# A change to a kernel

A Trainium2 kernel in Tile. Each change is traced through the code before it is run; then its result is given, and at the end why.

## The inputs

From the reference program:

~~~python
D_MODEL = 1024
BATCH = 1
SEQ = 512
DEPTH = 1
N_META = 16
D_FF = 2816
RET_HEADS = 4
RET_DK = 256
RET_DV = 512
RET_CHUNK = 128
ATT_HEADS = 8
ATT_DH = 128
IDX_HEADS = 8
IDX_DH = 64
TOPK_MAX = 256
DSA_QBLOCK = 32
ROPE_THETA = 10000.0
EPS = 1e-6
RET_QK = RET_HEADS * RET_DK
RET_V = RET_HEADS * RET_DV
ATT_W = ATT_HEADS * ATT_DH
IDX_Q = IDX_HEADS * IDX_DH
IN_SPLITS = (RET_QK, RET_QK, RET_V, RET_V, ATT_W, ATT_W, ATT_W, IDX_Q, IDX_DH, IDX_HEADS, D_MODEL, D_MODEL)
D_IN = sum(IN_SPLITS)
kernel_name = 'hybrid_retention_dsa_macaron'
_drawn_inputs = setup_inputs
def setup_inputs(seed: int = 0) -> dict:
    key = jax.random.key(seed)
    ks = jax.random.split(key, 16)
    f32 = jnp.float32
    def dense(k, fan_in, fan_out):
        return jax.random.normal(k, (DEPTH, fan_in, fan_out), f32) * fan_in ** -0.5
    def gain(k, shape):
        return 1.0 + 0.02 * jax.random.normal(k, shape, f32)
    return {
        'x': jax.random.normal(ks[0], (BATCH, SEQ, D_MODEL), f32),
        'meta_tokens': jax.random.normal(ks[1], (N_META, D_MODEL), f32),
        'ffn1_norm': gain(ks[2], (DEPTH, D_MODEL)),
        'ffn1_w_gate': dense(ks[3], D_MODEL, D_FF),
        'ffn1_w_up': dense(ks[4], D_MODEL, D_FF),
        'ffn1_w_down': dense(ks[5], D_FF, D_MODEL),
        'mix_norm': gain(ks[6], (DEPTH, D_MODEL)),
        'w_in': dense(ks[7], D_MODEL, D_IN),
        'w_ret_out': dense(ks[8], RET_V, D_MODEL),
        'w_att_out': dense(ks[9], ATT_W, D_MODEL),
        'w_mix_out': dense(ks[10], D_MODEL, D_MODEL),
        'ffn2_norm': gain(ks[11], (DEPTH, D_MODEL)),
        'ffn2_w_gate': dense(ks[12], D_MODEL, D_FF),
        'ffn2_w_up': dense(ks[13], D_MODEL, D_FF),
        'ffn2_w_down': dense(ks[14], D_FF, D_MODEL),
        'final_norm': gain(ks[15], (D_MODEL,)),
    }
def setup_inputs(seed=0):
    import zlib
    import numpy as np
    out = dict(_drawn_inputs(seed))
    spreads = {}
    factors = {'ffn1_norm': 5.001, 'mix_norm': 3.563, 'ffn2_norm': 7.467, 'final_norm': 2.86}
    for name, (base, spread) in spreads.items():
        noise = np.random.default_rng([zlib.crc32(name.encode()), seed]).standard_normal(out[name].shape)
        drawn = base * np.exp(spread * noise) if base else spread * noise
        out[name] = __import__('jax').numpy.asarray(drawn.astype(out[name].dtype))
    for name, factor in factors.items():
        out[name] = (out[name] * factor).astype(out[name].dtype)
    return out
~~~

## The kernel

This version passes the check below. Parts that the changes do not touch are left out, as marked.

~~~python
import math
from contextlib import ExitStack
import numpy as np
import concourse.bass as bass
import concourse.tile as tile
from concourse import mybir
from concourse.masks import make_identity
from concourse._compat import with_exitstack
F32 = mybir.dt.float32
F32R = mybir.dt.float32r
AF = mybir.ActivationFunctionType
ALU = mybir.AluOpType
PSUM = bass.MemoryType.PSUM
DRAM = bass.MemoryType.DRAM
P = 128
D = 1024
KD = D // P
S = 512
NM = 16
T = S + NM
TX = 576
WPAD = 64
# ... lines 23 to 27 left out
DK = 256
# ... lines 29 to 37 left out
OFF_RQ, OFF_RK, OFF_RV, OFF_RG = 0, 1024, 2048, 4096
OFF_AQ, OFF_AK, OFF_AV = 6144, 7168, 8192
OFF_IQ, OFF_IK, OFF_GR, OFF_GA = 9216, 9728, 9800, 10824
# ... lines 41 to 43 left out
def _constants():
    pos = np.arange(T, dtype=np.float32)
    rope = np.zeros((3, 2, P, T), np.float32)
    for i, d in enumerate((64, 128, 256)):
# ... lines 48 to 51 left out
        cos = np.tile(np.cos(ang), (reps, 1))
        sin = np.tile(np.sin(ang), (reps, 1))
        if d < 256:
            sign = np.where((np.arange(P) % d) < d // 2, -1.0, 1.0)
            sin = sin * sign[:, None]
        rope[i, 0] = cos.astype(np.float32)
        rope[i, 1] = sin.astype(np.float32)
# ... lines 59 to 68 left out
def kernel_body(ctx: ExitStack, tc: tile.TileContext, x, meta, g1, wg1, wu1, wd1, gm,
# ... lines 70 to 73 left out
    wg1, wu1, wd1, w_in = wg1[0], wu1[0], wd1[0], w_in[0]
    w_ro, w_ao, w_mo = w_ro[0], w_ao[0], w_mo[0]
    wg2, wu2, wd2 = wg2[0], wu2[0], wd2[0]
    ctx.enter_context(tc.manual_schedule(engines={mybir.EngineType.PE}))
    def pool(name, bufs=1, space=None, side=None):
        kw = {} if space is None else {"space": space}
        if side is not None:
            kw["side"] = side
        return tc.tile_pool(name=name, bufs=bufs, reuse_waits="tile", **kw)
    cpool = ctx.enter_context(tc.tile_pool(name="cpool", bufs=1))
    xpool = ctx.enter_context(tc.tile_pool(name="xpool", bufs=1))
    wpool = ctx.enter_context(tc.tile_pool(name="wpool", bufs=2))
    dpool = ctx.enter_context(tc.tile_pool(name="dpool", bufs=1, space=DRAM))
# ... lines 87 to 95 left out
    def split(src, hi, lo, eng=nc.vector):
        nc.scalar.activation(hi, src, AF.Copy)
        eng.tensor_tensor(lo, src, hi.bitcast(F32), ALU.subtract)
    def split_gain(src, gain, hi, lo):
        ins = nc.scalar.activation(hi, src, AF.Identity, scale=gain)
# ... lines 101 to 103 left out
    def load_w(src, nk, n):
        raw = wpool.tile([P, 2048], F32, tag="raw", name="raw", bufs=2)
# ... lines 106 to 116 left out
    def mm3(outs, w, xs, nk, first=True, last=True, onto=False):
# ... lines 118 to 124 left out
    class Cols:
        def __init__(self, src, c0, n, nk=KD, step=2):
            self.src, self.c0, self.n, self.nk, self.step = src, c0, n, nk, step
            self.at, self.raw = 0, None
        def next_at(self, i):
            self.at = i
        def next(self):
            i = self.at
            self.at += 1
            j = i % self.step
            if j == 0:
                n = min(self.step, self.n - i) * P
                c = self.c0 + i * P
                self.raw = load_w(self.src[: self.nk * P, c : c + n], self.nk, n)
            return split_w(self.raw[:, :, j * P : (j + 1) * P])
    xs_now = {}
    def new_x(k, at=0):
# ... lines 142 to 147 left out
    REAL = slice(NM, T)
# ... lines 149 to 153 left out
    tp = {}
    def tmp():
        if tp.get("make"):
            return tp["make"]()
        return tp["pool"].tile([P, T], F32, tag="tmp", name="tmp", bufs=tp["bufs"])
# ... lines 159 to 165 left out
    def rstd_of(col, n, dim, dst, sp, psum, tail):
# ... lines 167 to 181 left out
        ps = psum()
        for c0 in range(0, n, S):
            cs = slice(c0, min(c0 + S, n))
# ... lines 185 to 188 left out
    def wide(n):
        return -(-n // 64) * 64
    def add_square(h, ssum, first, tpool, n=T, bufs=2, eng=nc.gpsimd):
# ... lines 192 to 201 left out
    vst = dpool.tile([6, P, 4, 4, P], F32, name="vst")
    vd = dpool.tile([6, 2, P, P], F32, name="vd")
    fq = dpool.tile([P, 4, S], F32, name="fq")
    fs = dpool.tile([P, 4, S], F32, name="fs")
    fk = dpool.tile([2, P, T], F32, name="fk")
    gd = dpool.tile([2 * KD, P, S], F32, name="gd")
    def gap(p, n):
        nc.gpsimd.memset(p.tile([P, n], F32, tag=f"gap{n}", name="gap"), 0.0)
# ... lines 210 to 216 left out
    def steps_through(steps):
# ... lines 218 to 221 left out
        def upper(i):
            if i < len(steps):
                v = steps[i][1]()
                n, c = v.shape[1:]
                at = (*steps[i], w_at[0])[3]
# ... lines 227 to 244 left out
    class Sevens:
# ... lines 246 to 251 left out
        def room(self, name):
            return self.rooms.tile([P, 4, self.th], F32, tag=name, name=name, bufs=2)
        def token_sums(self, p):
            self.tt = [p.tile([P, 2, 4, self.width], F32R, tag=f"t{c}", name=f"t{c}") for c in "hl"]
# ... lines 256 to 308 left out
        def seven(self, src_w, f, take, soon=False):
# ... lines 310 to 318 left out
            def pre2():
                raw = d["raw"]
# ... lines 321 to 323 left out
            def pre3():
                raw, s = d["raw"], d["s"]
# ... lines 326 to 359 left out
        def pair_steps(self, f, soon):
            d, th = {}, self.th
            def take_gate(i, ps, other):
                if i == 0:
                    d["g"], d["st"] = self.room("g"), self.room("st")
                g, st = d["g"], d["st"]
                if other is not None:
                    nc.vector.tensor_tensor(g[:, i], ps[:, :th], other, ALU.add)
                if i == 1:
                    self.behind.append(lambda: nc.scalar.activation(st[:, 0:2], g[:, 0:2], AF.Silu))
                elif i == 2:
                    self.behind.append(lambda: nc.scalar.activation(st[:, 2], ps[:, :th], AF.Silu))
                elif i == 3:
                    nc.scalar.activation(st[:, 3], g[:, 3], AF.Silu)
            def take_up(i, ps, other):
                if i == 0:
                    d["u"] = self.room("g")
                u, st = d["u"], d["st"]
                tiles = u.rearrange("p (a b) t -> p a (b t)", a=2)
                if other is not None:
                    nc.vector.tensor_tensor(u[:, i], ps[:, :th], other, ALU.add)
# ... lines 381 to 386 left out
                    nc.vector.tensor_tensor(u[:, 2], ps[:, :th], st[:, 2], ALU.mult)
                    self.hidden(f, tiles[:, 1], (1,))()
                else:
                    nc.scalar.activation(u[:, 2], ps[:, :th], AF.Copy)
# ... lines 391 to 402 stand in the diff
        st_pool = sts.enter_context(pool("st"))
        banks = sts.enter_context(pool("stps", 4, PSUM))
        mm_pools, mm_count = [gps, gps], [0]
        def pair_tile(name):
            i = mm_count[0]
            mm_count[0] += 1
# ... lines 409 to 415 stand in the diff
        def gains_in(i, n):
# ... lines 417 to 423 stand in the diff
        idle = st_pool.tile([P, 512], F32R, tag="idle", name="idle")
        nc.vector.memset(idle.bitcast(F32), 1.0)
        half = (slice(0, D // 2), slice(D // 2, D))
        xt = [st_pool.tile([n, D], F32, tag=f"xt{b}", name=f"xt{b}") for b, (_, n) in enumerate(bounds)]
        def load_x(b, cs):
            t0, n = bounds[b]
            if b == 0:
                nc.scalar.dma_start(xt[0][:NM, cs], meta[:, cs])
                nc.sync.dma_start(xt[0][NM:, cs], x[0 : P - NM, cs])
            else:
                nc.sync.dma_start(xt[b][:, cs], x[t0 - NM : t0 - NM + n, cs])
        def load_first(raw, i, ks):
            src = wg1[:, i * P : (i + 1) * P].rearrange("(k p) c -> p k c", p=P)
            nc.sync.dma_start(raw[:, ks], src[:, ks])
        first_raw = [wpool.tile([P, 2048], F32, tag="raw", name="raw", bufs=2)[:, : KD * P]
                     .rearrange("p (k c) -> p k c", k=KD) for _ in range(2)]
        lo, hi = slice(0, 4), slice(4, 8)
        for cs, ks in zip(half, (lo, hi)):
            for b in range(2):
                load_x(b, cs)
            load_first(first_raw[0], 0, ks)
        load_first(first_raw[1], 1, slice(0, KD))
        for b in range(2, 5):
            load_x(b, slice(0, D))
# ... lines 448 to 460 left out
        def taken(t, i):
            ps, hs, w, ks = t
            xh, xl = xs(ks[i])
            split_gain(ps[:, i * w : (i + 1) * w], gains[:, 0, ks[i] : ks[i] + 1], xh[:, hs], xl[:, hs])
        def kept(t, on_act):
            ps, hs, w, ks = t
            n = len(ks)
            k = slice(ks[0] % 4, ks[-1] % 4 + 1, 2) if n > 1 else slice(ks[0] % 4, ks[0] % 4 + 1)
            dst = hT4[ks[0] // 4][:, k, hs]
# ... lines 470 to 474 left out
        def new_w():
            return [wpool.tile([P, 1024 + WPAD], F32R, tag=n, name=n, bufs=3)[:, w_at[0] : w_at[0] + 1024]
                    .rearrange("p (k c) -> p k c", k=KD) for n in ("whi", "wlo")]
        def gate_part(i, h, ks, which=(0, 1, 2)):
            o, sl = halves(pss[i], CUT0)[0][h]
            w = first_ws[i]
            for k in ks:
                xh, xl = xs(k)
                for j in which:
                    a, m = ((w[0], xh), (w[0], xl), (w[1], xh))[j]
                    nc.tensor.matmul(o, a[:, k, :], m[:, sl], start=k == 0 and j == 0, stop=k == KD - 1 and j == 2)
        def square(b):
# ... lines 487 to 493 stand in the diff
        with tc.manual_schedule(engines={mybir.EngineType.PE, mybir.EngineType.Activation, mybir.EngineType.DVE}):
            pss = [pair_tile("psg"), pair_tile("psg")]
            keep_busy(10)
# ... lines 497 to 501 left out
            def weights(i, ks):
                split(first_raw[i][:, ks], first_ws[i][0][:, ks], first_ws[i][1][:, ks])
            first = [turned(0, (0, 2)), turned(0, (1, 3))]
            taken(first[0], 0)
            taken(first[1], 0)
# ... lines 507 to 510 left out
            first += [turned(0, (4, 6)), turned(0, (5, 7))]
            gate_part(0, 0, (0, 1), (2,))
            taken(first[0], 1)
            taken(first[1], 1)
# ... lines 515 to 518 left out
            taken(first[2], 0)
# ... lines 520 to 579 left out
        tp.update(pool=nrms.enter_context(pool("nrm", 1, side="right")), bufs=3)
        with tc.manual_schedule(engines=BUSY):
# ... lines 582 to 590 left out
            raw = load_w(wg1[:, 2 * P : 4 * P], KD, 2 * P)
# ... lines 592 to 608 left out
            raw = load_w(wu1[:, 2 * P : 4 * P], KD, 2 * P)
# ... lines 610 to 626 left out
        def down(f0, nf, taken_by):
            raws = {}
            steps = []
# ... lines 630 to 654 left out
        steps = down(0, 4, keep_sums)
# ... lines 656 to 661 left out
        n_busy = len(steps)
        steps += down(groups[-1], 6, leave_tokens)
        dv = {}
        first, second = slice(0, 2 * P), slice(2 * P, 4 * P)
# ... lines 666 to 675 left out
        def room(name):
            return dv["pool"].tile([P, 1024], F32, tag="rm", name=name, bufs=4)
        def place(tag):
            return dv["pool"].tile([P, 4, S], F32, tag=tag, name=tag)
        def out_tile():
            return dv["pool"].tile([P, T], F32, tag="ev", name="ev", bufs=2)
# ... lines 682 to 685 left out
        def normed_out(i):
            ps, r = early_ps[i], R2[:, early[i][1]]
            if i > 6:
                t = out_tile()
                nc.vector.tensor_tensor(t, ps, r, ALU.mult)
                nc.gpsimd.dma_start(fk[i - 7], t)
                return
            t = dv["q"][:, i, :NL] if i < 4 else dv["s"][:, i - 4, :]
            nc.vector.tensor_tensor(t, ps, r, ALU.mult)
            if i == 3:
                nc.gpsimd.dma_start(fq[:, :, :NL], dv["q"][:, :, :NL])
            if i > 3:
                nc.gpsimd.dma_start(fs[:, i - 4, :], t)
# ... lines 699 to 711 left out
        def split_xn(ks, sl):
            for k in ks:
                split(hT[k][:, sl], *(t[:, sl] for t in xs(k)))
        def early_step(i):
            c0, sl = early[i]
# ... lines 717 to 742 left out
        def beside_3():
            for i in range(3):
                normed_out(i)
            units[0].load("21")
        def beside_4():
            normed_out(3)
            with_norm(range(4))
        def beside_5():
            normed_out(4)
            with_norm(range(4, 8))
            for j in range(2):
                nc.gpsimd.tensor_copy(xlast[:, 4 * j : 4 * j + 4, :NM], hT4[j][:, :, S:])
            add_ts(1, bq[1, 2], bq[1, 1])
            units[0].load("22")
        def beside_6():
            normed_out(5)
# ... lines 759 to 761 left out
        def beside_7():
            normed_out(6)
            add_ts(4, bq[2, 1], ts[2])
            add_ts(3, bq[2, 2], bq[1, 2])
            split_ts(3)
        def beside_8():
            for k in range(KD):
                new_x(k, XO)
# ... lines 770 to 776 stand in the diff
        class Values:
            PRODUCTS = [("11", "B11", "X"), ("12", "B21", "Z"), ("s2", "T2", "X"), ("s1", "T1", "Y"),
                        ("21", "T3", "X"), ("12", "B22", "Y"), ("22", "T4", "X")]
            def __init__(self, u, c0):
                self.u, self.c0, self.q, self.d = u, c0, {}, {}
            def load(self, n):
                r0, c0 = (int(n[1]) - 1) * 4 * P, self.c0 + (int(n[0]) - 1) * S
                t = self.q[n] = place(f"w{n}")
                for j in (0, 2):
                    rows = slice(r0 + j * P, r0 + (j + 2) * P)
                    nc.sync.dma_start(t[:, j : j + 2], w_in[rows, c0 : c0 + S].rearrange("(k p) c -> p k c", p=P))
            def sums(self, n, j):
# ... lines 789 to 792 left out
                if n == 1:
                    nc.vector.tensor_tensor(s1_, a21, a22, ALU.add)
                    nc.vector.tensor_tensor(s2_, s1_, a11, ALU.subtract)
                elif n == 3:
                    nc.vector.tensor_tensor(a21, a11, a21, ALU.subtract)
                else:
                    nc.vector.tensor_tensor(a12, a12, s2_, ALU.subtract)
            def tokens(self, name, k, t):
                if name[0] == "T":
# ... lines 802 to 827 left out
            def steps(self, nxt, beside):
# ... lines 829 to 831 left out
                def step(i):
                    n, name, bank_ = self.PRODUCTS[i // 2]
                    j, onto = i % 2 * 2, i // 2 in (2, 4, 5, 6)
                    def pre():
                        if i in early_sums:
                            self.sums(*early_sums[i])
                    def run(w, lower):
                        if i in (0, 6):
                            t_ = mm_tile(f"psv{bank_}")
                            d[bank_] = [t_[:, :S], t_[:, S:]]
                            d[bank_ + "w"] = t_
                        if i == 2:
                            d["Z"] = [sm_tile("psvZ") for _ in range(2)]
                        for t in range(2):
                            for k in range(2):
                                xh, xl = self.tokens(name, j + k, t)
                                for m, (a, b) in enumerate(((xh, w[0]), (xl, w[0]), (xh, w[1]))):
                                    nc.tensor.matmul(d[bank_][t], a, b[:, k, :], start=not onto and j + k + m == 0,
                                                     stop=j + k == 3 and m == 2, skip_group_check=onto)
                            if t == 0:
                                lower()
                        if i == 2:
                            self.last_tokens()
                        if i in (1, 5, 7):
                            d[i] = room("part")
                            nc.scalar.activation(self.by_columns(d[i]), self.by_tokens(d[bank_ + "w"]), AF.Copy)
                        if i == 3:
                            for t in range(2):
                                r = self.by_columns(d[1])[:, t]
                                nc.vector.tensor_tensor(r, d["Z"][t].rearrange("p (c d) -> p c d", c=4), r, ALU.add)
                            self.leave(0, 0, d[1])
                        if i == 9:
                            self.take("X", d[7])
                            self.leave(1, 1, d[7])
                        if i == 11:
                            self.take("Y", d[5])
                            self.leave(0, 1, d[5])
                        if i == 13:
                            r = room("part")
                            nc.scalar.activation(self.by_columns(r), self.by_tokens(d["Xw"]), AF.Copy)
                            self.leave(1, 0, r)
                        if i in beside:
                            beside[i]()
                        if nxt and i in after:
                            nxt.load(after[i])
                    return (pre, lambda: q[n][:, j : j + 2], run, XO)
                return [step(i) for i in range(14)]
        def gate_step(c0, i):
            raw = {}
            def pre():
                raw[0] = load_w(w_in[:, c0 : c0 + P], KD, P)
            def run(w, lower):
# ... lines 884 to 890 stand in the diff
        first_rg = []
        def rg_step(i):
            def pre():
                if i == 0:
                    early_raw["rg"] = load_w(w_in[:, OFF_RG : OFF_RG + 2 * P], KD, 2 * P)
            def run(w, lower):
                ps = sm_tile("psrg")
                mm3([(ps, REAL)], w, xs, KD)
                lower()
                first_rg.append(ps)
            return (pre, lambda: early_raw["rg"][:, :, i * P : (i + 1) * P], run, 0)
# ... lines 902 to 909 stand in the diff
            nc.vector.tensor_tensor(pr[:, 0, :], halves(psus[0])[1], st[0], ALU.mult)
            lower = s1.hidden(2, pr[:, 0, :], (0,))
            lower_t()
            lower()
            next(pipe)
            next(pipe)
            nc.vector.tensor_tensor(pr[:, 1, :], halves(psus[1])[1], st[1], ALU.mult)
            lower = s1.hidden(2, pr[:, 1, :], (1,))
            next(pipe)
            lower()
            next(pipe)
            plain_ps.close()
            s1.banks = bankst.enter_context(pool("f1banks", 8, PSUM))
            next(pipe)
            s1.split_t(2)
            s1.add_t(3, s1.quarter(2, 2), s1.quarter(1, 2))
            next(pipe)
            s1.split_t(3)
            next(pipe)
# ... lines 929 to 931 left out
            next(pipe)
            s1.split_x(range(4, 8), one)
            next(pipe)
            s1.add_t(4, s1.quarter(2, 1), s1.ts[2])
            for _ in range(3):
                next(pipe)
            s1.split_x(range(4, 8), two)
            s1.split_t(4)
            for _ in range(n_busy - 8):
# ... lines 941 to 948 stand in the diff
    def rope_tables(i, mp):
        c = mp.tile([P, T], F32, tag="cos", name="cos", bufs=1)
        s = mp.tile([P, T], F32, tag="sin", name="sin", bufs=1)
        nc.scalar.dma_start(c, rope[i, 0])
        nc.scalar.dma_start(s, rope[i, 1])
        return c, s
    def rope_swap(ps, cos, sin, half, n):
        a, b = tmp(), tmp()
        av, bv = a[:, :n], b[:, :n]
        for r in range(0, P, 2 * half):
            lo, hi = slice(r, r + half), slice(r + half, r + 2 * half)
            nc.scalar.activation(bv[hi], ps[lo], AF.Copy)
            nc.scalar.activation(bv[lo], ps[hi], AF.Copy)
        nc.vector.tensor_tensor(av, ps, cos, ALU.mult)
        nc.gpsimd.tensor_tensor(b[:, :n], b[:, :n], sin, ALU.mult)
        nc.vector.tensor_tensor(a[:, :n], a[:, :n], b[:, :n], ALU.add)
        return a[:, :n]
    sel = ExitStack()
    bp = sel.enter_context(pool("bp", 1, side="right"))
# ... lines 968 to 971 left out
    gap(bp, 8)
    ixs = ExitStack()
    ix = ixs.enter_context(pool("ix", 1, side="right"))
    def proj_real(cols, name):
        w = cols.next()
        ps = sm_tile(name)
        mm3([(ps, REAL)], w, xs, KD)
        return ps
    def proj_all(cols, name):
        w = cols.next()
        parts, ps = halves(mm_tile(name))
# ... lines 983 to 986 left out
    cosi, sini = (ix.tile([P, S], F32, tag=t, name=t) for t in ("cos", "sin"))
# ... lines 988 to 994 left out
    cos, sin = rope_tables(2, rtab)
# ... lines 996 to 1022 left out
    def index_steps():
# ... lines 1024 to 1028 left out
        for j in (3, 2, 1):
            n = P * (j + 1)
            for h0 in range(0, IH, 2):
                qh, ql = iq[h0 // 2]
                qs = slice((j - 1) * P, j * P)
                pair = [sm_tile("pssc") for _ in range(2)]
                for i, (a, b) in enumerate(((qh, ikh), (qh, ikl), (ql, ikh))):
                    for ps, r in zip(pair, (0, 64)):
                        nc.tensor.matmul(ps[:, :n], a[r : r + 64, qs], b[r : r + 64, :n], start=i == 0, stop=i == 2)
                rels = [tmp() for _ in pair]
                for rel, ps in zip(rels, pair):
                    nc.scalar.activation(rel[:, :n], ps[:, :n], AF.Relu)
                for h, rel in enumerate(rels, h0):
                    nc.vector.scalar_tensor_tensor(
                        score[j], rel[:, :n], wt[:, j, h : h + 1],
                        caus[:, S - n :] if h == 0 else score[j], ALU.mult, ALU.add)
                yield
    def select_steps():
# ... lines 1047 to 1049 left out
        for j in (3, 2, 1):
            for _ in range(TOPK // 8):
# ... lines 1052 to 1056 left out
    TR = 2 * 32 + NM
    def stacked(p, name, n):
        t = p.tile([P, n], F32R, tag=name, name=name)
        nc.gpsimd.memset(t[:TR].bitcast(F32), 0.0)
# ... lines 1061 to 1069 stand in the diff
    def place_tails(i):
        for r, part in ((0, 0), (32, 0), (64, 1)):
            nc.gpsimd.dma_start(tp["v"][r : r + NM].bitcast(F32).rearrange("q (c d) -> q c d", c=4),
                                vd[i, part].rearrange("(c q) d -> q c d", q=32)[:NM])
    def split_rows(src, t, order):
        nc.scalar.activation(t[:NM], src, AF.Copy)
        at = [32 * i for i in range(1, 3) if order[i] == "h"][0]
# ... lines 1077 to 1083 stand in the diff
        w = cols.next()
        ps = mm_tile("psgate")[:, :S] if wide else sm_tile("psgate")
        mm3([(ps, REAL)], w, xs, KD)
        t = gp.tile([P, S], F32, tag=tag, name="gate", bufs=2)
        nc.scalar.activation(t, ps, AF.Sigmoid)
# ... lines 1089 to 1101 stand in the diff
                nc.vector.tensor_tensor(t[:, :n], ps_, tb, ALU.mult)
# ... lines 1103 to 1118 stand in the diff
                w = cols.next()
                ps = sm_tile("psro")
                mm3([(ps, slice(0, S))], w, lambda k: o[k], DV // P)
                waiting.append((c, ps))
                if next(norm, None):
                    continue
                for d, ps in waiting:
                    if h == 0:
                        ins = nc.vector.tensor_tensor(acc_r[d], ps, rn, ALU.mult)
                    else:
                        t = tmp()
                        ins = nc.vector.tensor_tensor(t[:, :S], ps, rn, ALU.mult)
                        nc.gpsimd.tensor_tensor(acc_r[d], acc_r[d], t[:, :S], ALU.add)
                waiting.clear()
                step(ins)
        def step(after=None):
            if after is None:
                next(bg[0], None)
                return
            with tc.issue_after(after.ins):
                next(bg[0], None)
        def decayed(rq, rk, u):
            prob = []
            for kb in range(5):
# ... lines 1143 to 1145 left out
                ks = slice(kb * P, kb * P + kn)
# ... lines 1147 to 1153 left out
                if kb < 4:
                    ph = rt.tile([P, wide(n)], F32R, tag=f"ph{kb}", name="ph")[:, :n]
                    pl = rt.tile([P, wide(n)], F32R, tag=f"pl{kb}", name="pl")[:, :n]
                    split(t[:, :n], ph, pl)
                    prob.append((ph, pl))
                else:
                    split_rows(t[:NM, :NM], tp["p"][:, :NM], "hlh")
            return prob
        def weighted(ps, vb, prob):
# ... lines 1163 to 1167 left out
            nc.tensor.matmul(ps[:, KQ[4] :], vb[2], tp["p"][:TR, :NM], start=False, stop=True)
        def weigh(c, vb, sg, prob, ssum, o):
            ps = sm_tile("pspv")
            weighted(ps, vb, prob)
            add_square(ps, ssum, c == 0, rt, S, 1)
            t = tmp()
            nc.vector.tensor_tensor(t[:, :S], ps, sg, ALU.mult)
            oh, ol = (part[:, c, :] for part in parts)
            split(t[:, :S], oh, ol)
            o.append((oh, ol))
        bg = [iter(())]
        last_weigh = last_norm = last_out = None
        for h in range(RH + 1):
            if h == RH:
# ... lines 1182 to 1187 stand in the diff
                cols = Cols(w_in, OFF_RK + h * DK, 2)
                ka = proj_all(cols, "psrk")
                next(norm, None)
                step()
                kb_ = proj_all(cols, "psrk")
                next(norm, None)
# ... lines 1194 to 1216 stand in the diff
                qa = proj_real(cols, "psrq")
                step()
# ... lines 1219 to 1239 stand in the diff
                bg[0] = index_steps()
                cg.next_at(2)
            pend = None
# ... lines 1243 to 1254 stand in the diff
                if c:
                    weigh(*pend, prob, ssum, o)
                pend = (c, vs[c], sg)
            rn = rt.tile([P, S], F32, tag="rn", name="rn")
            last_weigh = lambda a=(*pend, prob, ssum, o): weigh(*a)
            last_norm = lambda psum, ssum=ssum, rn=rn: rstd_steps(ssum, S, DV, rn, rt, psum)
            last_out = lambda *n, a=(h, o, rn): ret_out(*a, *n)
        for _ in bg[0]:
            pass
        for c, t in enumerate(gates):
            gate_acc(2 + c, t)
        for c in range(2):
            t = rt.tile([P, S], F32, tag="ossum", name="gate", bufs=2)
# ... lines 1268 to 1275 stand in the diff
        nc.scalar.activation(t, ps, AF.Sigmoid)
        return t
    with pool("ao") as ao:
# ... lines 1279 to 1285 stand in the diff
            for j in range(4):
                wj = min(P * (j + 2), T)
                pj = at.tile([P, wj], F32, tag=f"pj{j}", name=f"pj{j}")
                if j < 3:
                    nc.gpsimd.memset(pj[:, NM + P * (j + 1) :], 0.0)
                prob.append(pj)
            tails(at, 48)
            cq, ck = (Cols(w_in, o_, AH, step=1) for o_ in (OFF_AQ, OFF_AK))
            scale = DH**-0.5
            def proj_q():
                w = cq.next()
                ps = sm_tile("psaq")
                mm3([(ps, REAL)], w, xs, KD)
                y = rope_swap(ps, cos[:, REAL], sin[:, REAL], 64, S)
                q = [at.tile([P, S], F32R, tag=f"aq{i}", name="aq") for i in range(2)]
                split(y, q[0], q[1])
                return q
            def proj_k():
                w = ck.next()
                parts, ps = halves(mm_tile("psak"))
                mm3(parts, w, xs, KD)
                y = rope_swap(ps, cos, sin, 64, T)
# ... lines 1308 to 1315 stand in the diff
                        ps = sm_tile("psS")
                        outs = [(ps[:, : max(n, 256)], slice(0, max(n, 256)))]
                        sv = ps[:, :n]
                    else:
                        outs, sv = halves(mm_tile("psS3"))
                    for i, (a, b) in enumerate(((q[0], k[0]), (q[0], k[1]), (q[1], k[0]))):
                        for o_, sl in outs:
                            nc.tensor.matmul(o_, a[:, qs], b[:, sl], start=i == 0, stop=i == 2)
                    s = tmp()
                    m = at.tile([P, 4], F32, tag="stat", name="stat", bufs=8)
                    nc.vector.tensor_tensor_reduce(s[:, :n], sv, bias[j], 1.0, MARK, ALU.add,
                                                   ALU.max, m[:, 0:1])
                    nc.vector.tensor_scalar(m[:, 1:2], m[:, 0:1], -scale, None, ALU.mult)
                    nc.scalar.activation(prob[j][:, :n], s[:, :n], AF.Exp, bias=m[:, 1:2], scale=scale,
                                         accum_out=m[:, 2:3])
                    nc.vector.reciprocal(m[:, 3:4], m[:, 2:3])
                    nc.vector.tensor_scalar(prob[j][:, :n], prob[j][:, :n], m[:, 3:4], None, ALU.mult)
            def transpose_p():
                parts = []
                for kb in range(4):
# ... lines 1336 to 1338 left out
                    if kb == 3:
                        nc.tensor.transpose(ps[:NM, 0:P], prob[3][:, 4 * P : T], ident)
                    n = S - KQ[kb]
                    ph = at.tile([P, wide(n)], F32R, tag=f"pth{kb}", name="pth")[:, :n]
                    pl = at.tile([P, wide(n)], F32R, tag=f"ptl{kb}", name="ptl")[:, :n]
                    split(ps[:, KQ[kb] :], ph, pl)
                    parts.append((ph, pl))
                split_rows(ps[:NM, P - NM : P], tp["p"][:, :NM], "hlh")
                return parts
            def weigh_v(h, parts, v):
                ps = mm_tile("psao")[:, :S]
                weighted(ps, v, parts)
                split(ps, *ao_parts[h])
            def wide_gate():
                if gr.at < gr.n:
# ... lines 1354 to 1386 stand in the diff
            for c in range(KD):
                w = cols.next()
                ps = sm_tile("psat")
                mm3([(ps, slice(0, S))], w, lambda k: ao_parts[k], KD)
                if c < n_left:
                    t = ou.tile([P, S], F32, tag="sa", name="sa", bufs=3)
                    nc.scalar.dma_start(t, gd[KD + c])
                else:
                    t = sa[c - n_left]
                nc.vector.tensor_tensor(t, ps, t, ALU.mult)
                nc.vector.tensor_tensor(t, t, acc_r[c], ALU.add)
                mh = mgp.tile([P, S], F32R, tag=f"mh{c}", name="mh")
                ml = mgp.tile([P, S], F32R, tag=f"ml{c}", name="ml")
                split(t, mh, ml)
                mg.append((mh, ml))
    hpool = ctx.enter_context(pool("hpool", 1))
# ... lines 1403 to 1406 left out
    s2.sums = ctx.enter_context(pool("sums2", 1))
    with pool("om") as ou:
        tp.update(pool=ou, bufs=3)
# ... lines 1410 to 1415 left out
        cols = Cols(w_mo, 0, KD)
# ... lines 1417 to 1447 left out
        for _ in norm:
# ... lines 1449 to 1454 left out
    with pool("hid2") as hidp, pool("f2ps", 8, PSUM) as f2ps, ExitStack() as later:
# ... lines 1456 to 1464 left out
        with tc.manual_schedule(engines=BUSY):
# ... lines 1466 to 1468 left out
            raw = load_w(wg2[:, 2 * P : 4 * P], KD, 2 * P)
# ... lines 1470 to 1480 left out
            raw = load_w(wu2[:, 2 * P : 4 * P], KD, 2 * P)
# ... lines 1482 to 1500 left out
        def down(f0, nf, n, taken_by):
            d = {}
            steps = []
            for at in range(n):
                c, k0 = divmod(at * 2, nf)
                def pre(at=at, c=c, k0=k0):
                    if at % 2 == 0:
                        d["raw"] = wpool.tile([P, 2048], F32, tag="raw", name="raw", bufs=2).rearrange("p (k c) -> p k c", k=4)
# ... lines 1509 to 1530 left out
        def finish(b, c):
            p, sums, hg = fin["p"], fin["sums"], fin["hg"]
            cs = slice(c * 512, (c + 1) * 512)
# ... lines 1534 to 1550 left out
        steps = down(0, 4, 4, keep)[0]
# ... lines 1552 to 1557 left out
        n_busy = len(steps)
        last_steps, last = down(groups[-1], 6, 4, finish)
        steps += last_steps
        pipe = steps_through(steps)
# ... lines 1562 to 1585 left out
        fp = fin["p"] = later.enter_context(pool("f2"))
# ... lines 1587 to 1590 left out
        for _ in pipe:
            pass
        f0 = groups[-1]
        raw = load_w(wd2[(f0 + 2) * P : (f0 + 6) * P, S:], 4, 512)
# ... lines 1595 to 1610 left out
def kernel(**inputs):
# ... lines 1612 to 1617 left out
    for name, a in given.items():
        arrays[f"in_{name}_dram"] = a
        args.append(nc.dram_tensor(f"in_{name}_dram", a.shape, mybir.dt.from_np(a.dtype), kind="ExternalInput").ap())
    for i, (shape, dtype) in enumerate(_OUTS):
        dt = mybir.dt.from_np(np.dtype(dtype))
        args.append(nc.dram_tensor(f"out_{i}_dram", shape, dt, kind="ExternalOutput").ap())
# ... lines 1624 to 1627 left out
~~~

## The check

Each version is built for the chip and then run in the instruction-level simulator with its race detector on. The run must end, and the outputs must be finite and agree with the reference within bounds. A version can fail by a data race, a semaphore race, a deadlock, NaN or inf, wrong values, a read of memory that it has not written, or a refusal by the build. The simulator fills memory that was never written with NaN and refuses most reads of bytes that still belong to an earlier tile. Tile gives a tile its slot at its first write; tiles of one tag take their slots in the order in which the code first writes them, while other ready work may be reordered; a deadlock over slots is found when the kernel is built. The race detector takes semaphore waits and drains, with what follows from them, as order. Queue order serves between TensorE's matmuls and transposes, except in the row-tile case below; on another engine it does not order a compute instruction's write after an earlier compute instruction's read, whatever the distance. It also counts as data races, when nothing orders them, two engines on one PSUM bank and 32-partition quadrant, reads included; two matmuls from different row tiles of one tiling mode into one bank and quadrant; and two Pool instructions in which different Q7 cores both read or both write the same 16 partitions, the cores being counted from each operand's start partition. A wait on an engine's compute instruction covers its earlier compute instructions. Most reads of SBUF or PSUM bytes last written under another tensor's name are refused, padding included.

## Change 1, to the kernel above

~~~diff
--- before.py
+++ after.py
@@ -391,12 +391,15 @@
                     nc.vector.tensor_tensor(u, u, st, ALU.mult)
                     self.behind.append(lambda: self.behind.append(self.hidden(f, tiles)))
             return self.seven(self.wg, f, take_gate) + self.seven(self.wu, f, take_up, soon)
+    GAP1 = 152
     mixps, mx = ExitStack(), {}
     def sm_tile(name):
         return mx["sm"].tile([P, S], F32, tag="sm", name=name)
     def mm_tile(name):
         return mx["mm"].tile([P, 1024], F32, tag="mm", name=name)
-    with pool("f1") as fp, ExitStack() as later:
+    f1s = ExitStack()
+    fp = f1s.enter_context(pool("f1"))
+    with ExitStack() as later:
         plain_ps = ExitStack()
         gps = plain_ps.enter_context(pool("gps", 2, PSUM))
         sts = ExitStack()
@@ -409,7 +412,7 @@
             return mm_pools[i % len(mm_pools)].tile([P, 1024], F32, tag="mm", name=name)
         def bank(name):
             return banks.tile([P, S], F32, tag="bank", name=name)
-        grow = [fp.tile([KD * n, P], F32, tag=f"grow{n}", name="grow") for n in (1, 2)]
+        grow = [st_pool.tile([KD * n, P], F32, tag=f"grow{n}", name="grow") for n in (1, 2)]
         nc.scalar.dma_start(grow[0], g1.rearrange("(k p) -> k p", p=P))
         for i, g in enumerate((gm, g2)):
             nc.gpsimd.dma_start(grow[1][i * KD : (i + 1) * KD, :], g.rearrange("(k p) -> k p", p=P))
@@ -417,7 +420,8 @@
             pg = bank("psgt")
             nc.tensor.transpose(pg[:, : n * KD], grow[n - 1], ident[: n * KD, : n * KD])
             nc.vector.tensor_copy(gains[:, i : i + n, :].rearrange("p a k -> p (a k)"), pg[:, : n * KD])
-        hT4 = [fp.tile([P, 4, T], F32, tag=f"hT{k}", name=f"hT{k}") for k in range(KD // 4)]
+        hall = fp.tile([P, 4352], F32, tag="hT", name="hT")
+        hT4 = [hall[:, 4 * k * T : 4 * (k + 1) * T].rearrange("p (k t) -> p k t", k=4) for k in range(KD // 4)]
         hT = [hT4[k // 4][:, k % 4, :] for k in range(KD)]
         sides = [[(0, P), (P, P)], [(2 * P, P), (3 * P, P), (4 * P, NM)]]
         bounds = [b for side in sides for b in side]
@@ -487,7 +491,7 @@
             n = bounds[b][1]
             nc.scalar.activation(junk[:n], xt[b], AF.Square, accum_out=sums[:n, b : b + 1])
         tp.update(pool=st_pool, bufs=3)
-        gap(fp, 24)
+        gap(fp, GAP1)
         sums = fp.tile([P, 5], F32, tag="sums", name="sums")
         nc.gpsimd.memset(sums, 1.0)
         junk = st_pool.tile([P, D], F32, tag="junk", name="junk")
@@ -770,7 +774,35 @@
             split_xn(range(4), first)
             normed_out(7)
         beside = [beside_0, lambda: next(dv["norm"]), beside_2, beside_3, beside_4, beside_5, beside_6, beside_7, beside_8]
-        meanwhile = {0: lambda: (split_xn(range(4, 8), first), normed_out(8)),
+        ret_k, ret_q = [], []
+        tables = []
+        def bring():
+            hall_r = fp.tile([P, 4352], F32R, tag="hT", name="rqk")
+            for at, c0, width, n in ((ret_k, 0, 576, T), (ret_q, 2304, S, S)):
+                at.extend(tuple(hall_r[:, c0 + (2 * j + i) * width :][:, :n] for j in range(2)) for i in range(2))
+            for i in range(2):
+                nc.sync.dma_start(ret_k[i][0].bitcast(F32), fk[i])
+                nc.sync.dma_start(ret_q[i][0].bitcast(F32), fs[:, 1 + i, :])
+                tables.append(out_tile())
+                nc.sync.dma_start(tables[i], rope[2, i])
+        def rope_ops(at, cols):
+            a, b = (p[0].bitcast(F32) for p in at)
+            cs, sn = (t[:, cols] for t in tables)
+            t1, t2 = (room("rope")[:, : cols.stop - cols.start] for _ in range(2))
+            tt = nc.vector.tensor_tensor
+            return [lambda: tt(t1, a, cs, ALU.mult), lambda: tt(t2, b, sn, ALU.mult),
+                    lambda: tt(t1, t1, t2, ALU.subtract), lambda: tt(t2, a, sn, ALU.mult),
+                    lambda: split(t1, *at[0]), lambda: tt(t1, b, cs, ALU.mult),
+                    lambda: tt(t2, t2, t1, ALU.add), lambda: split(t2, *at[1])]
+        def rope_beside(at, cols):
+            ops = []
+            def do(i, j):
+                if i == 0:
+                    ops.extend(rope_ops(at, cols))
+                for op in ops[i:j]:
+                    op()
+            return {2: lambda: do(0, 2), 8: lambda: do(2, 4), 10: lambda: do(4, 5), 12: lambda: do(5, 7), 13: lambda: do(7, 8)}
+        meanwhile = {10: bring, 0: lambda: (split_xn(range(4, 8), first), normed_out(8)),
                      2: lambda: split_ts(4),
                      4: lambda: split_xn(range(4, 8), slice(2 * P, T)),
                      6: lambda: split_xn(range(4), slice(2 * P, T))}
@@ -884,7 +916,7 @@
                 ps = sm_tile("psgate")
                 mm3([(ps, REAL)], w, xs, KD)
                 lower()
-                t = out_tile()[:, :S]
+                t = room("gate")[:, :S]
                 nc.scalar.activation(t, ps, AF.Sigmoid)
                 nc.gpsimd.dma_start(gd[i], t)
             return (pre, lambda: raw[0], run, 0)
@@ -902,8 +934,10 @@
         units = [Values(0, OFF_RV), Values(1, OFF_RV + 2 * S), Values(2, OFF_AV)]
         steps += [early_step(i) for i in range(len(early))]
         steps += units[0].steps(units[1], meanwhile) + [gate_step(OFF_GR, 0)]
-        steps += units[1].steps(units[2], {}) + [gate_step(OFF_GR + P, 1)]
-        steps += units[2].steps(None, {}) + [rg_step(0), rg_step(1), gate_step(OFF_GA, KD)]
+        steps += units[1].steps(units[2], rope_beside(ret_k, slice(0, T))) + [gate_step(OFF_GR + P, 1)]
+        steps += units[2].steps(None, rope_beside(ret_q, REAL))
+        n_dense = len(steps)
+        steps += [rg_step(0), rg_step(1)]
         pipe = steps_through(steps)
         with tc.manual_schedule(engines=BUSY):
             pr = s1.spare("l", "pr")
@@ -941,8 +975,8 @@
                 next(pipe)
             wss.close()
             sqp.append(sqs.enter_context(pool("sq", 1, side="right")))
-            for _ in pipe:
-                pass
+            for _ in range(n_dense - n_busy):
+                next(pipe)
         dense.close()
         tp["make"] = None
     w_at[0] = 0
@@ -1061,9 +1095,7 @@
         return t
     def tails(p, n):
         tp.update(v=stacked(p, "vtail", S), p=stacked(p, "ptail", n))
-    def load_values(i, parts):
-        raw = wpool.tile([P, 2048], F32, tag="raw", name="raw", bufs=2).rearrange("p (c t) -> p c t", c=4)
-        nc.sync.dma_start(raw, vst[i].rearrange("p c b d -> p c (b d)"))
+    def split_values(raw, parts):
         for c in (0, 2):
             split(raw[:, c : c + 2], *(p[:, c : c + 2, :] for p in parts))
         return [(parts[0][:, c, :], parts[1][:, c, :], tp["v"][:TR, c * P : (c + 1) * P]) for c in range(4)]
@@ -1077,7 +1109,7 @@
         nc.scalar.activation(t[at : at + NM], src, AF.Copy)
         at = 32 * order.index("l")
         nc.vector.tensor_tensor(t[at : at + NM], src, t[:NM].bitcast(F32), ALU.subtract)
-    accs = ExitStack()
+    accs, vrs = ExitStack(), ExitStack()
     acc_r = []
     gr = Cols(w_in, OFF_GR + 2 * P, 2)
     def gate(cols, gp, tag="gate", wide=False):
@@ -1089,13 +1121,18 @@
         return t
     def gate_acc(c, t):
         nc.gpsimd.tensor_tensor(acc_r[c], acc_r[c], t, ALU.mult)
+    def fetch_values(i, raw):
+        nc.sync.dma_start(raw, vst[i].rearrange("p c b d -> p (c b d)"))
+        return raw.rearrange("p (c t) -> p c t", c=4)
+    def vraw():
+        return vr["pool"].tile([P, 2048], F32, tag="vraw", name="vraw")
+    vr = {}
     with pool("rt") as rt:
         tp.update(pool=rt, bufs=7)
         parts = [rt.tile([P, 4, S], F32R, tag=f"vo{i}", name="vo") for i in range(2)]
         gap(rt, 16)
         tails(rt, 64)
-        def rope_pair(pa, pb, cs, sn, n, name):
-            outp = []
+        def rope_pair(pa, pb, cs, sn, n, at):
             prod = {}
             for nm, ps_, tb in (("ac", pa, cs), ("as", pa, sn), ("bc", pb, cs), ("bs", pb, sn)):
                 t = tmp()
@@ -1103,16 +1140,9 @@
                 prod[nm] = t[:, :n]
             for i, (u, v, op) in enumerate((("ac", "bs", ALU.subtract), ("bc", "as", ALU.add))):
                 nc.gpsimd.tensor_tensor(prod[u], prod[u], prod[v], op)
-                h = rt.tile([P, wide(n)], F32R, tag=f"{name}h{i}", name=f"{name}h")[:, :n]
-                l = rt.tile([P, wide(n)], F32R, tag=f"{name}l{i}", name=f"{name}l")[:, :n]
-                split(prod[u], h, l)
-                outp.append((h, l))
-            return outp
+                split(prod[u], *at[i])
+            return at
         def ret_out(h, o, rn, norm=iter(())):
-            if h == 0:
-                ixs.close()
-                ap = accs.enter_context(pool("acc", 1, side="right"))
-                acc_r.extend(ap.tile([P, S], F32, tag=f"accr{c}", name=f"accr{c}") for c in range(KD))
             cols = Cols(w_ro[h * DV : (h + 1) * DV, :], 0, KD, DV // P)
             waiting = []
             for c in range(KD):
@@ -1182,6 +1212,7 @@
                 gates = [gate(gr, rt, "sg")]
                 last_weigh()
                 gates.append(gate(gr, rt, "sg"))
+                raw = fetch_values(4, vraw())
                 last_out(last_norm(lambda: mm_tile("psn")[:, :S]))
                 break
             def keys():
@@ -1194,23 +1225,22 @@
                 return ka, kb_
             u = rt.tile([P, UW], F32, tag="u", name="u")
             cg = Cols(w_in, OFF_RG + h * DV, 4)
-            def gated(ps=None):
-                if ps is None:
-                    ps = proj_real(cg, "psrg")
+            def silu_of(ps):
                 sg = rt.tile([P, S], F32, tag="sg", name="sg", bufs=2)
-                ins = nc.scalar.activation(sg, ps, AF.Silu)
+                nc.scalar.activation(sg, ps, AF.Silu)
+                return sg
+            def gated():
+                sg = silu_of(proj_real(cg, "psrg"))
                 step()
                 return sg
             if h == 0:
-                qs = [rt.tile([P, S], F32, tag="ossum", name="qs", bufs=2) for _ in range(2)]
-                ks = [tmp() for _ in range(2)]
-                for i in range(2):
-                    nc.sync.dma_start(ks[i], fk[i])
-                    nc.scalar.dma_start(qs[i], fs[:, 1 + i, :])
                 nc.scalar.dma_start(u, decay[h])
-                sgs = [gated(ps) for ps in first_rg]
-                rq = rope_pair(*qs, cos[:, REAL], sin[:, REAL], S, "rq")
-                rk = rope_pair(*ks, cos, sin, T, "rk")
+                place_tails(0)
+                raw = fetch_values(0, wpool.tile([P, 2048], F32, tag="raw", name="raw", bufs=2))
+                for _ in pipe:
+                    pass
+                sgs = [silu_of(ps) for ps in first_rg]
+                rq, rk = ret_q, ret_k
             else:
                 nc.scalar.dma_start(u, decay[h])
                 cols = Cols(w_in, OFF_RQ + h * DK, 2)
@@ -1219,21 +1249,26 @@
                 last_weigh()
                 step()
                 qb = proj_real(cols, "psrq")
+                step()
                 norm = last_norm(lambda: sm_tile("psn"))
                 next(norm, None)
-                step()
-                rq = rope_pair(qa, qb, cos[:, REAL], sin[:, REAL], S, "rq")
-                rk = rope_pair(*keys(), cos, sin, T, "rk")
+                rq = rope_pair(qa, qb, cos[:, REAL], sin[:, REAL], S, ret_q)
+                rk = rope_pair(*keys(), cos, sin, T, ret_k)
                 step()
                 if h == 1:
                     for _ in bg[0]:
                         pass
                     bg[0] = select_steps()
+                    ixs.close()
+                    ap = accs.enter_context(pool("acc", 1, side="right"))
+                    acc_r.extend(ap.tile([P, S], F32, tag=f"accr{c}", name=f"accr{c}") for c in range(KD))
+                    vr["pool"] = vrs.enter_context(pool("vraw", 1, side="right"))
+                place_tails(h)
+                raw = fetch_values(h, vraw())
                 last_out()
-            place_tails(h)
-            vs = load_values(h, parts)
             o = []
             prob = decayed(rq, rk, u)
+            vs = split_values(raw, parts)
             ssum = rt.tile([P, S], F32, tag="ossum", name="ossum", bufs=2)
             if h == 0:
                 index_ropes()
@@ -1243,12 +1278,13 @@
             for c in range(4):
                 if h == 0:
                     ps = proj_real(cg, "psrg") if c < 2 else None
+                    if c < 2:
+                        step()
                     if c < 3:
                         weigh(c, vs[c], sgs[c], prob, ssum, o)
                         step()
-                        step()
                     if c < 2:
-                        sgs.append(gated(ps))
+                        sgs.append(silu_of(ps))
                     pend = (c, vs[c], sgs[c])
                     continue
                 sg = gated()
@@ -1268,8 +1304,9 @@
             nc.scalar.dma_start(t, gd[c])
             gate_acc(c, t)
     rtabs.close()
+    f1s.close()
     gr = Cols(w_in, OFF_GR + 4 * P, KD - 4, step=1)
-    ga = Cols(w_in, OFF_GA + P, KD - 1, step=1)
+    ga = Cols(w_in, OFF_GA, KD, step=1)
     def gate_a(ps):
         mm3([(ps, REAL)], ga.next(), xs, KD)
         t = tp["pool"].tile([P, S], F32, tag="gate", name="gate", bufs=2)
@@ -1279,7 +1316,7 @@
         vo = [ao.tile([P, AH, S], F32R, tag=f"vo{i}", name="vo") for i in range(2)]
         ao_parts = [(vo[0][:, c, :], vo[1][:, c, :]) for c in range(AH)]
         with pool("at") as at:
-            tp.update(pool=at, bufs=8)
+            tp.update(pool=at, bufs=7)
             cos, sin = rope_tables(1, at)
             gap(at, 32)
             prob = []
@@ -1308,8 +1345,8 @@
                 k = [at.tile([P, TX], F32R, tag=f"ak{i}", name="ak")[:, :T] for i in range(2)]
                 split(y, k[0], k[1])
                 return k
-            def scores(q, k, order=(3, 2, 1, 0)):
-                for j in order:
+            def scores(q, k):
+                for j in (2, 1, 0, 3):
                     n = NM + P * (j + 1)
                     qs = slice(j * P, (j + 1) * P)
                     if j < 3:
@@ -1354,33 +1391,37 @@
                     gate_acc(KD - gr.n + gr.at, gate(gr, at, wide=True))
                 else:
                     t = gate_a(mm_tile("psga")[:, :S])
-                    nc.sync.dma_start(gd[KD + ga.at], t)
+                    nc.sync.dma_start(gd[KD + ga.at - 1], t)
             place_tails(4)
-            vs = load_values(4, [v[:, :4, :] for v in vo])
             k, q = proj_k(), proj_q()
+            wide_gate()
             for h in range(AH):
                 more = h + 1 < AH
                 scores(q, k)
+                if h == 0:
+                    vs = split_values(raw, [v[:, :4, :] for v in vo])
+                    raw = fetch_values(5, vraw())
                 if more:
                     q, k = proj_q(), proj_k()
                 else:
                     wide_gate()
                     wide_gate()
                 pt = transpose_p()
-                if h == 1:
-                    more_vs = load_values(5, [v[:, 4:, :] for v in vo])
                 wide_gate()
                 weigh_v(h, pt, vs[h])
+                if h == 1:
+                    more_vs = split_values(raw, [v[:, 4:, :] for v in vo])
                 if h == 3:
                     place_tails(5)
                     vs += more_vs
+        vrs.close()
         mgs = ExitStack()
         mgp = mgs.enter_context(pool("mgp", 1, side="right"))
         mg = []
         with pool("ou") as ou:
             tp.update(pool=ou, bufs=3)
             sa = []
-            n_left = ga.at + 1
+            n_left = ga.at
             while ga.at < ga.n:
                 sa.append(gate_a(sm_tile("psga")))
             cols = Cols(w_ao, 0, KD)
~~~

### Trace

1. Hunks in order.
 - `f1` moves from a `with` to `f1s`. `grow` moves to `st_pool`.
 - The two hT tiles become one `hall` [P,4352], tag "hT". The gap goes from 24 to `GAP1` = 152.
 - New `bring`, `rope_ops` and `rope_beside`; `meanwhile[10] = bring`.
 - The gate step's tile moves from tag "ev" to "rm".
 - `gate_step(OFF_GA, KD)` is dropped. The two rg steps run after `dense.close()`.
 - `load_values` splits into `fetch_values` and `split_values`, with a new right-side pool `vraw`.
 - `rope_pair` writes into `ret_q`/`ret_k`. `ixs.close()` and the `acc` opening move out of `ret_out`.
 - In h == 0 some `step()` calls move. `f1s.close()` follows `rtabs.close()`, and `ga` covers all KD columns.
 - In attention: tmp bufs 7, a new score order, one more `wide_gate`, later value splits.

2. Does the f1 space shift? `hall` grows by 4352 − 4224 = 128 words (512 B) and the gap by 128 words (512 B). `grow` takes away 2 × 512 B. The net change in f1 is zero, and `st_pool` gains 1024 B. `gains_in` uses `bank`, so it must run before the `sts` pools close; `grow` is therefore alive when read.

3. Do the `ret_k`/`ret_q` pieces fit and stay disjoint? ret_k starts are 0, 576, 1152 and 1728, each 528 wide, ending by 2304. ret_q starts are 2304, 2816, 3328 and 3840, each 512 wide, ending at 4352. Item i holds hi at (0+i) and lo at (2+i), so no two overlap. The widths equal the old `wide(n)` ones. The old padding 528..575 was never written by `split`, so passing readers did not read it.

4. Is `hall` finished when `bring` makes the second "hT" tile in its single slot? The printed reads include `split_xn` and the `xlast` copy. The last are `4: split_xn(range(4, 8), ...)` and `6: split_xn(range(4), ...)`, and `bring` is at step 10. Its first write, the DMA into `ret_k[0][0]`, waits on those earlier readers. Lines 802 to 827 are left out; the printed token products use `xs` and the T sums, already split.

5. Are `fk` and `fs` complete by then? `fk[0]` comes from `normed_out(7)` in `beside_8` and `fk[1]` from `normed_out(8)` at step 0. `fs[:, 1]` and `fs[:, 2]` come from `normed_out(5)` and `(6)`. All are tracked DRAM tiles written in earlier code. The Trainium skill's page "DMA: Bandwidth & Descriptors" says only a completion wait orders dependent DMAs; Tile issues that wait here.

6. Could tag "ev", bufs 2, deadlock? Its printed writers are normed_out 7, normed_out 8, then tables[0] and tables[1]. The first two are freed by their stores. The tables stay until units[2] step 12, and the gate steps, the later "ev" users, now take "rm". No other printed line calls `out_tile`.

7. Tag "rm", 4 slots. After units[0] the order is r, gate, then units[1]: d1, rest (from `last_tokens`), t1, t2, d5, d7, r, gate. t1 and t2 can take the slots of units[0]'s r and gate tile (stored). d5 and d7 can take those of rest and d1, left at steps 2 and 3. r at step 13 can take that of d7, left at step 9. The next gate can take that of d5, left at step 11. Each claim waits on earlier work, so manual order cannot lock. units[2] repeats this.

8. Is the rotation right when done in place? Ops are t1 = a·cos, t2 = b·sin, t1 −= t2, t2 = a·sin, and only then `split(t1, *at[0])` overwrites a. Then t1 = b·cos, t2 += t1, and `split(t2, *at[1])` overwrites b. The results a·cos − b·sin and b·cos + a·sin match `rope_pair`. Ranges 0–2, 2–4, 4–5, 5–7, 7–8 cover all eight ops once. For q the table slice is REAL, 512 wide. The DMA and reads use `bitcast(F32)`; hi and lo are later written as F32R.

9. Does the pipe leave exactly the two rg steps? Printed calls give 12 + (n_busy − 8) = n_busy + 4 before `wss.close()`, so `steps_through` seems to need about four leading calls; its body is left out. The new loop adds n_dense − n_busy, the same lead before n_dense. Even one step more stays legal: rg runs use `sm_tile`, `wpool` and `early_raw`, none of them a dense tile in the printed code, and `first_rg` is filled before it is read, since `for _ in pipe: pass` precedes `silu_of`.

10. Raw slots in h == 0: the fetch takes one of two "raw" slots and holds it until `split_values(raw, parts)` after `decayed`. No printed weight load comes between except what the pipe may still hold, and that uses the other slot. `index_ropes` loads follow the split.

11. "sg", bufs 2: sgs[2] needs sgs[0] freed by `weigh(0)`, which now still precedes `silu_of(ps)`. Between `proj_real` and that silu lie six sm tiles, as before (psw, pair, pspv, pair instead of pspv, psw, pair, pair). The silu needs only pspv, and with four slots pspv can take the slot of psw or of a pair tile, once read, so its wait can end.

12. Values for h ≥ 1: `parts` also holds the previous head's o. `split_values` now follows `last_out()`, whose matmuls read o. `place_tails(h)` follows `last_weigh()`, the last reader of the old tails. "vraw" has one slot: head h's raw is split before head h+1's fetch; fetch 4 follows head 3's split; fetch 5 follows `vs = split_values(...)` in attention. vo[:, 4:] is filled at h == 1 and overwritten only from h == 4.

13. Pool order: on the right, `ix` closes, then `acc` and `vraw` open; `vrs.close()` precedes `mgp`. `index_steps` is drained before `ixs.close()`, and `ret_out` uses `acc_r` afterwards. On the left, `rt` closes, then rtabs, then f1, after the last `decayed`. The rt pool loses 4·2048 + 4·2304 = 17408 B, exactly `hall`. The vraw total (8192 B, against 2112 B saved by bufs 7 in `at`) cannot be formed from what is printed.

14. Gates: `wide_gate` runs 1 + 8 + 2 = 11 times: 4 for gr, 7 for ga. `gd[KD + ga.at - 1]` is evaluated after `next`, so it writes c = 0..6. `n_left` = 7 loads those, and sa holds column 7. The removed gate step's column 0 is recomputed by `ga`. Score order only permutes independent j, and prob[3] is finished before the transposes.

15. Weighing: no fault is met in the printed lines. The riskiest new access is the second "hT" tile over `hall`, closed by `split_xn(range(4), slice(2 * P, T))` at step 6 before `bring` at 10. What remains is space for `vraw` and the left-out "ev" or hT users. The forecast is a pass.

Verdict before the run: it passes the check (chance of passing: 76 in 100).

### Result

The version passed the check. It also gave the right result on a Trainium2 chip.

## Why change 1 passed

A near version produced NaN or inf:

~~~text
NonfiniteError: gd_89 has 65536 nan elements, 100%
~~~

From that version to this one:

~~~diff
--- before.py
+++ after.py
@@ -1307,5 +1307,5 @@
     f1s.close()
     gr = Cols(w_in, OFF_GR + 4 * P, KD - 4, step=1)
-    ga = Cols(w_in, OFF_GA + P, KD - 1, step=1)
+    ga = Cols(w_in, OFF_GA, KD, step=1)
     def gate_a(ps):
         mm3([(ps, REAL)], ga.next(), xs, KD)
@@ -1392,5 +1392,5 @@
                 else:
                     t = gate_a(mm_tile("psga")[:, :S])
-                    nc.sync.dma_start(gd[KD + ga.at], t)
+                    nc.sync.dma_start(gd[KD + ga.at - 1], t)
             place_tails(4)
             k, q = proj_k(), proj_q()
@@ -1422,5 +1422,5 @@
             tp.update(pool=ou, bufs=3)
             sa = []
-            n_left = ga.at + 1
+            n_left = ga.at
             while ga.at < ga.n:
                 sa.append(gate_a(sm_tile("psga")))
~~~

The easiest place to break is the attention gates' hand-over through `gd`. The change drops `gate_step(OFF_GA, KD)`, whose `nc.gpsimd.dma_start(gd[i], t)` was the writer of `gd[KD]`. In its place `ga = Cols(w_in, OFF_GA, KD, step=1)` starts at column 0.

`wide_gate` runs 1 + 8 + 2 = 11 times: four calls serve `gr` and seven serve `ga`. `gate_a` advances `ga.at` before `gd[KD + ga.at - 1]` is evaluated, so slabs `KD` to `KD + 6` are written. `n_left = ga.at` is 7, so exactly those are loaded, and column 7 comes from `sa`.

The near version kept `OFF_GA + P`, `gd[KD + ga.at]` and `ga.at + 1`. Its seven calls wrote `KD + 1` to `KD + 7`, `n_left` became 8, and `nc.scalar.dma_start(t, gd[KD + c])` at c = 0 read a slab that nothing wrote. The message fits: 65536 = 128 × 512, one whole `gd` slab, 100% NaN; that this slab is `gd[KD]` follows from the code. In the kernel before the change the same three lines were right because that gate step filled slab `KD`.

The deciding rule is the check's: memory never written holds NaN.

The trace in hindsight. The forecast was right. Step 14 decided it: 11 calls, 4 for `gr`, 7 for `ga`, writes c = 0..6, `n_left` = 7, column 7 in `sa`. These counts hold when redone.



Step 9 rested on the left-out body of `steps_through`, step 11 on a slot count of four that is not printed, step 4 on left-out token lines, and step 13 could not total the space for `vraw`. The pass settles these for the build and the simulator: the pools fit, the second "hT" tile finds its slot, and the pipe's lead is workable. The separate chip run gave the right result.

To carry over. When a change removes the step that filled slot 0 of a DRAM hand-over, check that the replacement's start column, store index and load count all shift together, by listing the slabs written and the slabs read.
